# A change to a kernel

A Trainium2 kernel in Tile. Each change is traced through the code before it is run; then its result is given, and at the end why.

## The inputs

From the reference program:

~~~python
D_MODEL = 1024
BATCH = 1
SEQ = 256
DEPTH = 2
GRID_W = 64
CTX_LEN = 256
HEAD_DIM = 64
BLOCK = 128
ROPE_BASE = 10000.0
EPS = 1e-6
NEG_INF = -1e30
CONV_DIM = 512
CONV_WIDTH = 31
WIN_HEADS = 8
WIN_KV_HEADS = 2
WINDOW = 128
RET_HEADS = 4
RET_QK_DIM = 64
RET_V_DIM = 128
RET_CHUNK = 128
GLB_HEADS = 8
GLB_KV_HEADS = 2
N_BRANCH = 4
BRANCH_DIM = 512
D_FF = 2816
FFN_CONV_WIDTH = 3
IN_SIZES = (2 * CONV_DIM,
            WIN_HEADS * HEAD_DIM, WIN_KV_HEADS * HEAD_DIM, WIN_KV_HEADS * HEAD_DIM,
            RET_HEADS * RET_QK_DIM, RET_HEADS * RET_QK_DIM, RET_HEADS * RET_V_DIM, RET_HEADS * RET_V_DIM,
            GLB_HEADS * HEAD_DIM, GLB_KV_HEADS * HEAD_DIM, GLB_KV_HEADS * HEAD_DIM,
            N_BRANCH * D_MODEL)
IN_DIM = sum(IN_SIZES)
IN_OFFSETS = tuple(int(v) for v in np.cumsum(IN_SIZES)[:-1])
kernel_name = "hybrid_gated_branch_diffusion_trunk"
_first_inputs = setup_inputs
_narrow_inputs = setup_inputs
~~~

The reference program's inputs, by name, type and shape:

~~~text
x: float32 [1, 256, 1024]
c: float32 [1, 1024]
ctx: float32 [1, 256, 1024]
c_ctx: float32 [1024]
ada_w: float32 [2, 1024, 6144]
ada_b: float32 [2, 6144]
norm_g: float32 [2, 4, 1024]
w_in: float32 [2, 1024, 8192]
a_dw: float32 [2, 31, 512]
a_dw_b: float32 [2, 512]
a_ln_g: float32 [2, 512]
a_ln_b: float32 [2, 512]
b_sink: float32 [2, 8]
c_decay_logit: float32 [2, 2, 4]
c_gn_g: float32 [2, 512]
d_qn_g: float32 [2, 64]
d_kn_g: float32 [2, 64]
w_br: float32 [2, 4, 512, 1024]
w_o: float32 [2, 1024, 1024]
f_up: float32 [2, 1024, 5632]
f_dw: float32 [2, 3, 5632]
f_dw_b: float32 [2, 5632]
f_down: float32 [2, 2816, 1024]
~~~

## The kernel

This version passes the check below. Parts that the changes do not touch are left out, as marked.

~~~python
from collections import deque
from contextlib import ExitStack
import concourse.bass as bass
import concourse.tile as tile
from concourse import mybir
from concourse._compat import with_exitstack
F32 = mybir.dt.float32
F32R = mybir.dt.float32r
AF = mybir.ActivationFunctionType
ALU = mybir.AluOpType
AX = mybir.AxisListType.X
D = 1024
KD = 8
T = 512
EPS = 1e-6
NPAIR = 22
FD_GROUPS = ((0, 8), (8, 8), (16, 6))
V_NORM, V_ADAB, V_ADW, V_ADB, V_ALG, V_ALB, V_FDW, V_FDB, V_END = 0, 32, 80, 204, 208, 212, 216, 348, 392
R_SINK, R_DEC, R_QN, R_KN, R_END = 0, 8, 16, 80, 144
MERGE_ORDER = (1, 3, 0, 2)
NT = 60
NRAW = 5
SIDE = 8
NW = 5
class Model:
    LAT = 0.25
    OWN = {"PE": 0.0, "DVE": 0.1, "ACT": 0.1, "POOL": 0.1, "DMA": 0.25}
    def __init__(self):
        self.clock = dict.fromkeys(("PE", "DVE", "ACT", "POOL", "DMA"), 0.0)
        self.wrote, self.read, self.before, self.by = {}, {}, {}, {}
    @staticmethod
    def span(ap):
        lo = ap.offset
        return lo, lo + sum((n - 1) * st for st, n in list(ap.ap)[1:])
    def at(self, table, ap):
        e = table.get(ap.name)
        if not e:
            return 0.0
        lo, hi = self.span(ap)
        return max((t for (a, b), t in e.items() if a <= hi and lo <= b), default=0.0)
    def ready(self, ap):
        return self.at(self.wrote, ap) + self.LAT
    def last(self, name):
        return max([0.0, *self.wrote.get(name, {}).values(), *self.read.get(name, {}).values()])
# ... lines 45 to 55 left out
        done = end + (2.0 if eng == "DMA" else 0.0)
# ... lines 57 to 61 left out
def _size(ap):
    n = 1
    for x in ap.shape[1:]:
        n *= x
    return n
class Engine:
    def __init__(self, model, engine, name):
        self.m, self.e, self.n = model, engine, name
# ... lines 70 to 108 left out
class Flow:
    STREAMS = (("chain", 3.0), ("chain2", 3.0), ("pv", 2.0), ("main", 1.5), ("aux", 1.5), ("fill", 1.0))
    def __init__(self, model):
        self.m = model
        self.post = []
        self.q = {s: deque() for s, _ in self.STREAMS}
        self.wait = {}
        self.weights = None
        self.idle_work = deque()
    def now(self):
        return self.m.clock["PE"]
    def add(self, stream, *gens):
        self.q[stream].extend(gens)
    def after(self, gen):
        self.step(gen)
        if gen in self.wait:
            self.post.append(gen)
    def step(self, gen):
        try:
            self.wait[gen] = next(gen) or ()
            return True
        except StopIteration:
            self.wait.pop(gen, None)
            return False
    def there(self, gen, slack=0.1):
        t = self.now() + slack
        return all((x() if callable(x) else self.m.ready(x) <= t) for x in self.wait.get(gen, ()))
    def behind(self, us):
        t = self.now() + us
        return max(self.m.clock["DVE"], self.m.clock["ACT"]) > t
# ... lines 139 to 155 left out
    def until(self, cond):
        n = 0
        while not cond():
# ... lines 159 to 168 left out
            self.m.clock["PE"] += 0.1
    def drain(self, *streams):
        self.until(lambda: not any(self.q[s] for s in streams))
    def flush(self):
        self.until(lambda: not self.post)
# ... lines 174 to 193 left out
):
    nc = tc.nc
    PSUM = bass.MemoryType.PSUM
    model = Model()
    act, dve, pool, pe, dma = (
        Engine(model, e, n)
        for e, n in ((nc.scalar, "ACT"), (nc.vector, "DVE"), (nc.gpsimd, "POOL"), (nc.tensor, "PE"), (nc.sync, "DMA"))
    )
    flow = Flow(model)
    ctx.enter_context(tc.manual_schedule())
    const = ctx.enter_context(tc.tile_pool(name="const", bufs=1))
    wp = ctx.enter_context(tc.tile_pool(name="wp", bufs=2))
    tp = ctx.enter_context(tc.tile_pool(name="tp", bufs=1))
    sp = ctx.enter_context(tc.tile_pool(name="sp", bufs=4))
    psp = ctx.enter_context(tc.tile_pool(name="psp", bufs=1, space=PSUM))
    order = {}
    def turn(t, tag, bufs):
        h = order.setdefault(tag, [])
        if len(h) >= bufs:
            model.before[t.name] = h[-bufs]
        h.append(t.name)
        return t
    def tmp(name, dt=F32):
        return tp.tile([128, 512], dt, tag="t", name=name, bufs=NT)
    def tmps(count, name, width, dt=F32):
        if width == 512:
            return [tmp(name, dt) for _ in range(count)]
        r = []
        for _ in range(count // 2):
            t = tmp(name, dt)
            r += [t[:, 0:256], t[:, 256:512]]
        return r
    def half_tmp(name):
        return turn(tp.tile([128, 256], F32, tag="q", name=name, bufs=4), "q", 4)
    def small(n, name, bufs=4):
        return sp.tile([128, n], F32, tag=f"{name}{n}", name=name, bufs=bufs)
    CAP = {"m": 4, "s": 4, "t": 2, "v": 1}
    used = dict.fromkeys(CAP, 0)
    bank_of, freed = {}, deque()
    def avail(tag, n=1):
        return lambda: used[tag] + n <= CAP[tag] and sum(used.values()) + n <= (8 if tag == "m" else SIDE)
    def bank(tag, name):
        if not avail(tag)():
            flow.until(avail(tag))
        used[tag] += 1
        t = psp.tile([128, 512], F32, tag="p", name=name, bufs=8)
        if len(bank_of) + len(freed) >= 8:
            model.before[t.name] = freed.popleft()
        bank_of[t.name] = tag
        return t
    def free(t):
        used[bank_of.pop(t.name)] -= 1
        freed.append(t.name)
    cT = const.tile([128, KD, 2], F32, name="cT")
    cst_sb = const.tile([128, 640], F32, name="cst_sb")
    vec_sb = const.tile([128, 2, V_END], F32, name="vec_sb")
    row_sb = const.tile([128, 2, R_END], F32, name="row_sb")
# ... lines 251 to 255 left out
    def load_x():
        xs[:] = [[], []]
        for s in range(2):
            for k in range(0, KD, 2):
                t = tmp("xs")
                dma.dma_start(out=t, in_=x_t[:, s, k:k + 2].rearrange("p k t -> p (k t)"))
                xs[s] += [t[:, 0:256], t[:, 256:512]]
    load_x()
    ident = cst_sb[:, 0:128]
    CC = cst_sb[:, 384:512].rearrange("p (t d) -> p t d", t=2)
    SS = cst_sb[:, 512:640].rearrange("p (t d) -> p t d", t=2)
    identr = const.tile([128, 128], F32R, name="identr")
    masks = const.tile([128, 2, 128], F32R, name="masks")
    ones = const.tile([128, 1], F32, name="ones")
    mhalf = const.tile([128, 16], F32, name="mhalf")
    cS = const.tile([128, KD, 32], F32, name="cS")
    cth = const.tile([128, KD, 2], F32, name="cth")
    hh, hl = [None] * KD, [None] * KD
    ada = const.tile([128, 48, 2], F32, name="ada")
    gain = const.tile([128, 4, KD, 2], F32, name="gain")
    ada_next = const.tile([128, 16, 2], F32, name="ada_next")
    gain_next = const.tile([128, KD, 2], F32, name="gain_next")
    lgs, hdws, hlgs, nsinks, tabs = [], [], [], [], []
    def layer_tables(l):
        row = lambda off, n: row_sb[:, l, off:off + n]
        lg = const.tile([128, 8], F32, name=f"lg{l}")
        lt = const.tile([128, 8], F32, name=f"lt{l}")
# ... lines 283 to 288 left out
        ns = const.tile([128, 8], F32, name=f"nsink{l}")
# ... lines 290 to 292 left out
        for nm, off in (("q", R_QN), ("k", R_KN)):
            ct = const.tile([128, 2, 64], F32, name=f"cc{nm}{l}")
            stb = const.tile([128, 2, 64], F32, name=f"ss{nm}{l}")
# ... lines 296 to 304 left out
        hdw = const.tile([128, 124], F32, name=f"hdw{l}")
        dve.tensor_scalar(out=hdw, in0=vec_sb[:, l, V_ADW:V_ADW + 124], scalar1=0.5, scalar2=None, op0=ALU.mult)
        hdws.append(hdw)
        hlg = const.tile([128, 8], F32, name=f"hlg{l}")
        dve.tensor_scalar(out=hlg, in0=vec_sb[:, l, V_ALG:V_ALG + 8], scalar1=0.5, scalar2=None, op0=ALU.mult)
        hlgs.append(hlg)
    def finish_decays():
        for lg, lt, dec in lgs:
            act.activation(out=lt, in_=lt, func=AF.Ln)
        for lg, lt, dec in lgs:
            dve.scalar_tensor_tensor(out=lg, in0=dec, scalar=0.0, in1=lt, op0=ALU.min, op1=ALU.subtract)
# ... lines 316 to 326 left out
    def high(src, hi, scale=None):
        if scale is None:
            act.copy(hi, src)
        else:
            act.activation(out=hi, in_=src, func=AF.Copy, scale=scale)
    def low(src, hi, lo, scale=None):
        if scale is None:
            dve.tensor_tensor(out=lo, in0=src, in1=hi.bitcast(F32), op=ALU.subtract)
        else:
            dve.scalar_tensor_tensor(
                out=lo, in0=src, scalar=scale, in1=hi.bitcast(F32), op0=ALU.mult, op1=ALU.subtract
            )
    def mm3(ps, sh, sl, mh, ml, start, stop):
        pe.matmul(ps, sh, mh, start=start, stop=False)
        pe.matmul(ps, sh, ml, start=False, stop=False)
        pe.matmul(ps, sl, mh, start=False, stop=stop)
    def chunks(ps_w, rh, rl, cs, nk, c0=0, pre=None):
        for k in range(nk):
            if pre:
                pre(k)
            for ps, w in ps_w:
                mm3(ps[:, cs], w[0][:, k, c0:c0 + 128], w[1][:, k, c0:c0 + 128], rh(k)[:, cs], rl(k)[:, cs],
                    k == 0, k == nk - 1)
                flow.poll()
    def rsqrt(out_, in_, n):
        pool.tensor_tensor(out=out_, in0=in_, in1=mhalf[:, :n], op=ALU.pow)
    def half(s):
        return slice(256 * s, 256 * s + 256)
    H = lambda k: hh[k]
    L = lambda k: hl[k]
    def plan_layer(l):
        full = l == 0
        tmg = lambda g: [(w_tm[l, g, i], 1024) for i in range(4)]
        fm = lambda c: [(w_fm[l, c], 1024)]
        a = []
        for c in range(4):
            a += fm(8 + c) + fm(4 + c)
        c_ = [p for c in range(4) for p in fm(c)] + tmg(3) + tmg(4)
        p = (tmg(1) + tmg(0) + a if full else a + tmg(1) + tmg(0)) + tmg(2)
        for n_, i in enumerate(MERGE_ORDER):
            if n_ == 2:
                p += c_
            for q in range(4):
                p += fm(12 + 8 * i + 2 * q) + [(w_br[l, i, q], 1024)] + fm(12 + 8 * i + 2 * q + 1)
        p += [(w_o[l, c], 1024) for c in range(8)]
        for gi, (p0, nk) in enumerate(FD_GROUPS):
            for k in range(nk):
                p += [(f_up[l, 2 * (p0 + k)], 1024), (f_up[l, 2 * (p0 + k) + 1], 1024)]
                if gi and k == 1:
                    p += [(f_d8[l, gi - 1, c], 1024) for c in range(8)]
        p += [(f_d6[l, c], 768) for c in range(8)]
        return p
    plan = plan_layer(0) + plan_layer(1)
    raws, ready = {}, {}
    pos = {"dma": 0, "split": 0, "take": 0, "live": 0}
    def w_dma():
        j = pos["dma"]
        if j < len(plan):
            pos["dma"] += 1
            src, m = plan[j]
            raws[j] = turn(wp.tile([128, 1024], F32, tag="raw", name="raw", bufs=NRAW), "raw", NRAW)
            dma.dma_start(out=raws[j][:, :m], in_=src.rearrange("p k n -> p (k n)"))
    def split_gen():
        for j, (_, m) in enumerate(plan):
            yield (lambda: pos["live"] < NW and j in raws,)
            yield (raws[j],)
            pos["live"] += 1
            hi = turn(wp.tile([128, 1024], F32R, tag="wh", name="wh", bufs=NW), "wh", NW)
            lo = turn(wp.tile([128, 1024], F32R, tag="wl", name="wl", bufs=NW), "wl", NW)
# ... lines 396 to 409 left out
    def split_step():
        did = False
        for _ in range(2):
            if splitter in flow.wait and flow.there(splitter, 0.3):
                flow.step(splitter)
                did = True
        return did
    flow.weights = split_step
    def take(k):
        j = pos["take"]
        pos["take"] += 1
        flow.until(lambda: pos["split"] > j)
        m = plan[j][1]
        return [t[:, :m].rearrange("p (k n) -> p k n", k=k) for t in ready.pop(j)]
    def drop():
        pos["live"] -= 1
    def ada_load(l, j):
        r = []
        for k in range(KD):
            t = tmp("adw")
            dma.dma_start(out=t, in_=ada_w[l, j, k])
            r.append(t)
        return r
    ada_done = set()
    def ada_gen(l, j, raw, nxt=False):
# ... lines 435 to 457 left out
        kind, hf = divmod(j, 2)
        idx = {1: 0, 2: 1, 4: 2, 5: 3}.get(kind)
        if idx is not None:
            ks = slice(4 * hf, 4 * hf + 4)
# ... lines 462 to 468 left out
    def ada_stream(l, js, nxt=False):
        for j in js:
            raw = ada_load(l, j)
            yield from ada_gen(l, j, raw, nxt)
    def ada_need(l, *js):
        return lambda: all((l, j) in ada_done for j in js)
    def norm_row(S):
        yield (avail("s"), S)
        b = bank("s", "nrm")
        for j in range(2):
            pe.matmul(b[:, 256 + j:257 + j], S[:, 128 * j:128 * j + 128], ones, start=True, stop=True)
        v = small(2, "nv")
        dve.tensor_scalar(out=v, in0=b[:, 256:258], scalar1=1.0 / D, scalar2=EPS, op0=ALU.mult, op1=ALU.add)
# ... lines 482 to 484 left out
        for j in range(2):
            pe.matmul(
                b[:, 128 * j:128 * j + 128], r[:, j:j + 1].to_broadcast([128, 128]), ident, start=True, stop=True
            )
        return b
    def add_sq(S, src, first):
        if first:
            act.activation(out=S, in_=src, func=AF.Square)
        else:
            q = half_tmp("q")
            act.activation(out=q, in_=src, func=AF.Square)
            dve.tensor_tensor(out=S, in0=S, in1=q, op=ALU.add)
    def new_S(name):
        return tp.tile([128, 256], F32, tag="S", name=name, bufs=4)
    hready = set()
    def need(k, segs):
        flow.until(lambda: all((s, k) in hready for s in segs))
    def modulate(which, s, b, ks=range(KD), nxt=False):
        sh0 = (0, 24)[which]
        A, G = (ada_next, gain_next) if nxt else (ada, gain[:, (0, 2)[which]])
        R = b[:, 0:256]
        prev = None
        def rest(k, t):
            dve.scalar_tensor_tensor(
                out=hl[k][:, half(s)], in0=t, scalar=A[:, sh0 + k, s:s + 1], in1=hh[k][:, half(s)].bitcast(F32),
                op0=ALU.add, op1=ALU.subtract,
            )
            hready.add((s, k))
# ... lines 513 to 526 left out
    def residual(which, s, ys, b, Sx=None, out_dma=False):
        R = b[:, 0:256]
        prev = None
        def add(k, t):
            dve.tensor_tensor(out=xs[s][k], in0=xs[s][k], in1=t, op=ALU.add)
            if Sx is not None:
                add_sq(Sx, xs[s][k], k == 0)
            if out_dma:
                dma.dma_start(out=out[k], in_=xs[s][k])
# ... lines 536 to 546 left out
    def norm_chain(l, which, s, ys, S):
        nxt = which == 1
        yield (ada_need(l, 4, 5) if which == 0 else ada_need(l, 10, 11),)
        b = yield from norm_row(S)
        Sx = new_S("Sx")
        yield
        yield from residual(which, s, ys, b, Sx)
        free(b)
        b = yield from norm_row(Sx)
        yield (ada_need(l + 1, 0, 1, 2, 3) if nxt else ada_need(l, 6, 7, 8, 9),)
        yield from modulate(0 if nxt else 1, s, b, nxt=nxt)
        free(b)
    def hv(ap, nh):
        return ap.rearrange("p (h d) -> p h d", h=nh)
    def rope(dst, tmp2, src, cc, ss, lead):
        lead = (slice(None),) * lead
        dve.tensor_tensor(out=dst, in0=src, in1=cc, op=ALU.mult)
        for a, b in ((0, 32), (32, 0)):
            ia, ib = lead + (slice(a, a + 32),), lead + (slice(b, b + 32),)
            dve.tensor_tensor(out=tmp2[ia], in0=src[ib], in1=ss[ia], op=ALU.mult)
        dve.tensor_tensor(out=dst, in0=dst, in1=tmp2, op=ALU.add)
    def k_gen(l, br, st):
        yield (lambda: st["kv_there"] == 4,)
        kv = st["kv"]
        yield kv
        st["KT"] = [tmp("KT", F32R) for _ in range(4)]
        kds = []
        for p in range(2):
            kk = tmp("k0")
            k4 = kk[:, 0:256].rearrange("p (t h d) -> p t h d", t=2, h=2)
            kp = kv[p].rearrange("p (t c) -> p t c", t=2)[:, :, 0:128]
            src = kp.rearrange("p t (h d) -> p t h d", h=2)
            if br == "D":
                act.activation(out=kk[:, 256:512].rearrange("p (t d) -> p t d", t=2),
                               in_=kp, func=AF.Square)
                yield (kk,)
                v, r = small(4, "hv"), small(4, "hr")
                dve.tensor_reduce(out=v, in_=hv(kk[:, 256:512], 4), axis=AX, op=ALU.add)
                dve.tensor_scalar(out=v, in0=v, scalar1=1.0 / 64, scalar2=EPS, op0=ALU.mult, op1=ALU.add)
                rsqrt(r, v, 4)
                yield (r,)
                dst = kk[:, 256:512].rearrange("p (t h d) -> p t h d", t=2, h=2)
                rb = r.rearrange("p (t h) -> p t h", t=2).unsqueeze(3).to_broadcast([128, 2, 2, 64])
                dve.tensor_tensor(out=dst, in0=src, in1=rb, op=ALU.mult)
                src = dst
            if p == 0:
                k2 = tmp("k2")
                cc, ss = st["ktab"]
                b4 = lambda t: t.unsqueeze(2).to_broadcast([128, 2, 2, 64])
                rope(k4, k2[:, 0:256].rearrange("p (t h d) -> p t h d", t=2, h=2), src, b4(cc), b4(ss), 3)
                src = k4
            elif br == "D":
                g = row_sb[:, l, R_KN:R_KN + 64].unsqueeze(1).unsqueeze(1).to_broadcast([128, 2, 2, 64])
                dve.tensor_tensor(out=k4, in0=src, in1=g, op=ALU.mult)
                src = k4
            yield (kk,)
            for t in range(2):
                kd = tmp("kd", F32R).rearrange("p (g a b d) -> p g a b d", g=2, a=2, b=2)
                rb = src[:, t].unsqueeze(2).to_broadcast([128, 2, 2, 64])
                act.copy(kd[:, :, 0], rb)
                yield (kd[:, :, 0],)
                dve.tensor_tensor(out=kd[:, :, 1], in0=rb, in1=kd[:, :, 0].bitcast(F32), op=ALU.subtract)
                kds.append(kd)
                yield
        for tt, kd in enumerate(kds):
            yield (avail("t"), kd)
            pt = bank("t", "ktp")
            for g in range(2):
                for a in range(2):
                    i = (2 * g + a) * 128
                    pe.transpose(
                        pt[:, i:i + 128], kd[:, g, a].rearrange("p b d -> p (b d)").bitcast(F32), ident
                    )
            yield (pt,)
            for i in range(4):
                act.copy(st["KT"][i][:, 128 * tt:128 * tt + 128], pt[:, 128 * i:128 * i + 128])
            free(pt)
        st["keys"] = True
# ... lines 625 to 677 left out
    def pv_gen(br, st, s, c, P):
        g = c // 2
        nk = 4 if s == 0 else 2
        off = 128 + 64 * g
        pv = None
        PT = {}
        def prod(kc):
            kt = kc + (0 if s == 0 else 2)
            for i in range(2):
                pe.matmul(
                    pv[64 * i:64 * i + 64, 0:256],
                    st["kv"][kt // 2][:, 256 * (kt % 2) + off:256 * (kt % 2) + off + 64],
                    PT[kc][:, 256 * i:256 * i + 256], start=(kc == 0), stop=(kc == nk - 1),
                )
        for kc in range(nk):
# ... lines 693 to 698 left out
            if kc:
                if pv is None:
                    yield (avail("v"), PT[kc - 1])
                    pv = bank("v", "pv")
                else:
                    yield (PT[kc - 1],)
# ... lines 705 to 711 left out
        prod(nk - 1)
        yield (pv,)
        yh, yl = st["yh"][c][:, half(s)], st["yl"][c][:, half(s)]
        high(pv[:, 0:256], yh)
        yield (yh,)
        low(pv[:, 0:256], yh, yl)
        free(pv)
    def attn_gen(br, st, segs):
        st["yh"] = tmps(4, "yh", 256 * len(segs), F32R)
        st["yl"] = tmps(4, "yl", 256 * len(segs), F32R)
        for s in segs:
            yield (lambda: st.get("keys") and (2 * s + 1, 1) in st["QT"],)
            nk = 4 if s == 0 else 2
            kw, k0 = 128 * nk, (0 if s == 0 else 256)
            for c in range(4):
                g = c // 2
                yield (lambda: len(flow.q["pv"]) < 2,)
                P = {}
                for q in range(2):
# ... lines 731 to 735 left out
                    for i in range(2):
                        h = 2 * c + i
                        sc = scs[i]
                        lhs = st["QT"][tt, h // 4][:, (h % 4) * 128:(h % 4) * 128 + 128]
                        last = not (br == "B" and s == 0)
                        pe.matmul(sc, lhs, st["KT"][2 * g][:, k0:k0 + kw], start=True, stop=False)
                        pe.matmul(sc, lhs, st["KT"][2 * g + 1][:, k0:k0 + kw], start=False, stop=last)
                        if not last:
                            b0 = 128 if q == 0 else 0
                            pe.matmul(sc[:, b0:b0 + 128], identr, masks[:, q, :], start=False, stop=True)
                    yield tuple(scs)
                    nm, nb = small(2, "nm"), small(2, "nb")
                    if s == 0:
                        for i in range(2):
                            dve.tensor_reduce(out=nm[:, i:i + 1], in_=scs[i], axis=AX, op=ALU.max, negate=True)
                    else:
                        dve.tensor_reduce(
                            out=nm, in_=banks[0].rearrange("p (h k) -> p h k", h=2), axis=AX, op=ALU.max, negate=True
                        )
                    if br == "B":
# ... lines 756 to 776 left out
                    dve.reciprocal(out=rs, in_=sm)
                    for i in range(2):
                        P[q, i] = ps_[i]
                        if model.clock["ACT"] + 0.4 < model.clock["DVE"]:
                            act.activation(out=ps_[i], in_=ps_[i], func=AF.Copy, scale=rs[:, i:i + 1])
                        else:
                            dve.tensor_scalar(
                                out=ps_[i], in0=ps_[i], scalar1=rs[:, i:i + 1], scalar2=None, op0=ALU.mult
                            )
                gen = pv_gen(br, st, s, c, P)
                flow.step(gen)
                flow.add("pv", gen)
        yield (lambda: not flow.q["pv"],)
        st["QT"].clear()
        del st["KT"]
    def layer(l, segs):
        full = len(segs) == 2
        n = len(segs)
        Tq = 256 * n
        cols = slice(0, Tq)
        qts = list(range(2 * n))
        lg, hdw, hlg = lgs[l][0], hdws[l], hlgs[l]
        def vcol(off, i=0):
            return vec_sb[:, l, off + i:off + i + 1]
        def seg3(t):
            return t[:, cols].rearrange("p (s t) -> p s t", s=n)
        def pair_tmp(lst, m, name, dt=F32):
            if lst[m] is None:
                lst[m - m % 2:m - m % 2 + 2] = tmps(2, name, Tq, dt)
            return lst[m]
        def tm_group(tts, evac, pre=None):
            ps = {}
            for k2 in range(4):
                wh, wl = take(2)
                for k in (2 * k2, 2 * k2 + 1):
                    if pre:
                        pre(k)
                    for tt in tts:
                        if k == 0:
                            ps[tt] = bank("m", "tm")
                        s = slice(128 * tt, 128 * tt + 128)
                        mm3(ps[tt], hh[k][:, s], hl[k][:, s], wh[:, k % 2, :], wl[:, k % 2, :], k == 0, k == KD - 1)
                        if k == KD - 1:
                            flow.after(evac(tt, ps[tt]))
                        flow.poll()
                drop()
        def to_sbuf(dst):
            def f(tt, ps):
                yield (ps,)
                t = tmp("tmo")
                act.copy(t, ps)
                free(ps)
                dst[tt] = t
            return f
        stB = {"QT": {}, "Q": {}, "ktab": (CC, SS), "qtab": (CC, SS), "nsink": nsinks[l], "kv_there": 0}
        stD = {"QT": {}, "Q": {}, "ktab": tabs[l]["k"], "qtab": tabs[l]["q"], "kv_there": 0}
        stA, stC = {}, {}
        def evac_kv(tt, ps):
            yield (ps,)
            for i, st in enumerate((stB, stD)):
                kv = st.setdefault("kv", [])
                if tt % 2 == 0:
                    kv.append(tmp("kv"))
                c = 256 * (tt % 2)
                act.copy(kv[tt // 2][:, c:c + 256], ps[:, 256 * i:256 * i + 256])
                st["kv_there"] += 1
            free(ps)
        zp, co = {}, {}
        def gate_a(c, pg, pa, box):
# ... lines 846 to 856 left out
            zp[c] = z
        def proj_a(pre=None):
            for c in range(4):
                pg, pa = bank("m", "pg"), bank("m", "pa")
                box = []
                w = take(8)
                if pre and c == 0:
                    w2 = take(8)
                    chunks([(pg, w), (pa, w2)], H, L, cols, KD, pre=pre)
                    drop()
                    drop()
                    flow.after(gate_a(c, pg, pa, box))
                else:
                    chunks([(pg, w)], H, L, cols, KD)
                    drop()
                    flow.after(gate_a(c, pg, pa, box))
                    w = take(8)
                    chunks([(pa, w)], H, L, cols, KD)
                    drop()
                box.append(1)
        def conv_gen(c0):
            cs = (c0, c0 + 1)
            yield (lambda: all(c in zp for c in cs),)
            yield tuple(zp[c] for c in cs)
            for c in cs:
                co[c] = tmp("co")
                act.activation(
                    out=co[c][:, cols], in_=zp[c][:, cols], func=AF.Identity, scale=hdw[:, 60 + c:61 + c],
                    bias=vcol(V_ADB, c),
                )
            yield tuple(co[c] for c in cs)
            for j in range(31):
                if j == 15:
                    continue
                a, b = max(15 - j, 0), max(j - 15, 0)
                for c in cs:
                    dve.scalar_tensor_tensor(
                        out=seg3(co[c])[:, :, a:256 - b], in0=seg3(zp[c])[:, :, b:256 - a],
                        scalar=hdw[:, 4 * j + c:4 * j + c + 1], in1=seg3(co[c])[:, :, a:256 - b],
                        op0=ALU.mult, op1=ALU.add,
                    )
                yield
            for c in cs:
                del zp[c]
        def conv_norm_gen():
            nt = len(qts)
            mv = sp.tile([128, 4, 2], F32, tag="amv", name="amv", bufs=1)
            for tt in qts:
                yield (avail("t"), *(co[c] for c in range(4)))
                pt = bank("t", "atp")
                for c in range(4):
                    pe.transpose(pt[:, c * 128:(c + 1) * 128], co[c][:, tt * 128:(tt + 1) * 128], ident)
                yield (pt,)
                bs = sp.tile([128, 6], F32, tag="abs", name="abs", bufs=2)
                dve.bn_stats(out=bs, in_=pt)
                dve.bn_aggr(out=mv[:, tt, :], in_=bs)
                free(pt)
            ve = sp.tile([128, 4], F32, tag="ave", name="ave", bufs=1)
            dve.tensor_scalar(out=ve[:, :nt], in0=mv[:, :nt, 1], scalar1=EPS, scalar2=None, op0=ALU.add)
            rr = sp.tile([128, 4, 2], F32, tag="arr", name="arr", bufs=1)
            rsqrt(rr[:, :nt, 0], ve[:, :nt], nt)
            yield (rr,)
            dve.tensor_tensor(out=rr[:, :nt, 1], in0=rr[:, :nt, 0], in1=mv[:, :nt, 0], op=ALU.mult)
            stA["yh"] = tmps(4, "yAh", Tq, F32R)
            stA["yl"] = tmps(4, "yAl", Tq, F32R)
            for i in range(2):
                yield (avail("t"), rr)
                b = bank("t", "abc")
                for tt in qts:
                    pe.matmul(
                        b[:, tt * 128:(tt + 1) * 128], rr[:, tt, i:i + 1].to_broadcast([128, 128]), ident,
                        start=True, stop=True,
                    )
                yield (b,)
                for c in range(4):
                    dve.tensor_tensor(
                        out=co[c][:, cols], in0=co[c][:, cols], in1=b[:, cols], op=(ALU.mult, ALU.subtract)[i]
                    )
                    if c == 1:
                        yield
                free(b)
            for c in range(4):
                th, v = tmp("ath"), tmp("av")
                t = co.pop(c)
                act.activation(
                    out=th[:, cols], in_=t[:, cols], func=AF.Tanh, scale=hlg[:, c:c + 1], bias=hlg[:, 4 + c:5 + c]
                )
                act.activation(
                    out=v[:, cols], in_=t[:, cols], func=AF.Identity, scale=vcol(V_ALG, c), bias=vcol(V_ALB, c)
                )
                yield (th, v)
                dve.scalar_tensor_tensor(
                    out=v[:, cols], in0=th[:, cols], scalar=1.0, in1=v[:, cols], op0=ALU.add, op1=ALU.mult
                )
                yield (v,)
                high(v[:, cols], stA["yh"][c][:, cols], scale=0.5)
                yield (stA["yh"][c],)
                low(v[:, cols], stA["yh"][c][:, cols], stA["yl"][c][:, cols], scale=0.5)
        CQ, CK, CV, CG = {}, {}, {}, {}
        cst_c = {}
        def proj_c():
            for u in range(4):
                dst, a = ((CQ, u) if u < 2 else (CK, u - 2))
                cw = cols if u < 2 else slice(0, T)
                p = bank("m", "cqk")
                chunks([(p, take(8))], H, L, cw, KD)
                drop()
                def ev(dst, a, p, cw):
                    yield (p,)
                    t = tmp("CQK")
                    act.copy(t[:, cw], p[:, cw])
                    free(p)
                    dst[a] = t
                flow.after(ev(dst, a, p, cw))
            tm_group(range(4), to_sbuf(CV))
            gn_sb = tmp("gn")
            dma.dma_start(out=gn_sb, in_=gn[l])
            cst_c["d"] = [tmp("dist") for _ in range(4)]
            for i in range(4):
                dma.dma_start(out=cst_c["d"][i], in_=dist[:, i])
            def evac_cg(tt, ps):
                yield (ps,)
                th = tmp("cth")
                act.activation(out=th, in_=ps, func=AF.Tanh, scale=0.5)
                yield (th,)
                g = tmp("CG")
                dve.scalar_tensor_tensor(out=g, in0=th, scalar=1.0, in1=ps, op0=ALU.add, op1=ALU.mult)
                free(ps)
                dve.tensor_tensor(out=g, in0=g, in1=gn_sb, op=ALU.mult)
                CG[tt] = g
            tm_group(qts, evac_cg)
        def ret_gen():
            dt_ = cst_c["d"]
            yield (*dt_, lambda: len(CG) == len(qts))
            stC["yh"], stC["yl"] = [], []
            for h in range(4):
                if h % 2 == 0:
                    stC["yh"] += tmps(2, "yCh", Tq, F32R)
                    stC["yl"] += tmps(2, "yCl", Tq, F32R)
                e1, e2, e3 = tmp("E"), tmp("E"), tmp("E")
                lf, lb = lg[:, h:h + 1], lg[:, 4 + h:5 + h]
                dve.tensor_scalar(out=e1, in0=dt_[0], scalar1=lf, scalar2=None, op0=ALU.mult)
                dve.scalar_tensor_tensor(out=e1, in0=dt_[1], scalar=lb, in1=e1, op0=ALU.mult, op1=ALU.add)
                act.activation(out=e2, in_=dt_[2], func=AF.Exp, scale=lf)
                act.activation(out=e3, in_=dt_[3], func=AF.Exp, scale=lb)
                yield (e1, e3)
                act.activation(out=e1, in_=e1, func=AF.Exp)
                dve.tensor_tensor(out=e2, in0=e2, in1=e3, op=ALU.add)
# ... lines 1005 to 1008 left out
                r = slice(64 * (h % 2), 64 * (h % 2) + 64)
                q, k = CQ[h // 2], CK[h // 2]
                scD = {}
                for s in segs:
                    for kind, js in ((("ll", (0, 1)), ("cl", (2, 3))) if s == 0 else (("cc", (2, 3)),)):
                        yield (avail("s"), q, k)
                        b = bank("s", "csc")
                        for i, j in enumerate(js):
                            pe.matmul(
                                b[:, 256 * i:256 * i + 256], k[r, 128 * j:128 * j + 128], q[r, half(s)],
                                start=True, stop=True,
                            )
                        yield (b,)
# ... lines 1022 to 1029 left out
                hs = slice(128 * h, 128 * h + 128)
                for tt in qts:
                    s, qq = divmod(tt, 2)
                    src = ([("ll", 0, 0), ("ll", 1, 1), ("cl", 0, 2), ("cl", 1, 3)] if s == 0
                           else [("cc", 0, 2), ("cc", 1, 3)])
                    yield tuple(scD[kind] for kind, _, _ in src)
                    for i, (kind, jc, kt) in enumerate(src):
                        a = 256 * jc + 128 * qq
                        pe.matmul(
                            o[:, 128 * tt:128 * tt + 128], scD[kind][:, a:a + 128], CV[kt][:, hs],
                            start=(i == 0), stop=(i == len(src) - 1),
                        )
                yield (o,)
                nt = len(qts)
                bs = sp.tile([128, 4, 6], F32, tag="cbs", name="cbs", bufs=2)
                mv = sp.tile([128, 4, 2], F32, tag="cmv", name="cmv", bufs=2)
                ve, rr = small(4, "cve", 2), small(4, "crr", 2)
                for tt in qts:
                    dve.bn_stats(out=bs[:, tt, :], in_=o[:, 128 * tt:128 * tt + 128])
                    dve.bn_aggr(out=mv[:, tt, :], in_=bs[:, tt, :])
# ... lines 1050 to 1052 left out
                y = tmp("cy")
                for tt in qts:
                    ts = slice(128 * tt, 128 * tt + 128)
                    dve.tensor_scalar(
                        out=y[:, ts], in0=o[:, ts], scalar1=mv[:, tt, 0:1], scalar2=rr[:, tt:tt + 1],
                        op0=ALU.subtract, op1=ALU.mult,
                    )
                    dve.tensor_tensor(out=y[:, ts], in0=y[:, ts], in1=CG[tt][:, hs], op=ALU.mult)
                free(o)
                yield (avail("t"), y)
                pt = bank("t", "cyt")
                for tt in qts:
                    pe.transpose(pt[:, 128 * tt:128 * tt + 128], y[:, 128 * tt:128 * tt + 128], ident)
                yield (pt,)
                yh = stC["yh"][h][:, cols]
                high(pt[:, cols], yh, scale=0.5)
                yield (yh,)
                low(pt[:, cols], yh, stC["yl"][h][:, cols], scale=0.5)
                free(pt)
            for d_ in (CQ, CK, CV, CG, cst_c):
                d_.clear()
        acc, acch, accl = [None] * KD, [None] * KD, [None] * KD
        def combine(m, pg, pb, box, first, last):
            yield (pg,)
            th = tmp("mth")
            act.activation(out=th[:, cols], in_=pg[:, cols], func=AF.Tanh, scale=0.5)
            free(pg)
            yield (lambda: box,)
            yield (th, pb)
            o = pair_tmp(acc, m, "acc") if first else th
            dve.scalar_tensor_tensor(
                out=o[:, cols], in0=th[:, cols], scalar=1.0, in1=pb[:, cols], op0=ALU.add, op1=ALU.mult
            )
            free(pb)
            if not first:
                dve.tensor_tensor(out=acc[m][:, cols], in0=acc[m][:, cols], in1=th[:, cols], op=ALU.add)
            if last:
                yield (acc[m][:, cols],)
                ah, al = pair_tmp(acch, m, "ah", F32R), pair_tmp(accl, m, "al", F32R)
                high(acc[m][:, cols], ah[:, cols], scale=0.5)
                yield (ah[:, cols],)
                low(acc[m][:, cols], ah[:, cols], al[:, cols], scale=0.5)
        def merge(st, first=False, last=False, there=None):
            wb = None
            for m in range(KD):
                pg, pb = bank("m", "mg"), bank("m", "mb")
                box = []
                chunks([(pg, take(8))], H, L, cols, KD)
                drop()
                flow.after(combine(m, pg, pb, box, first, last))
                if m % 2 == 0:
                    wb = take(4)
                if there and m == 0:
                    flow.until(there)
                chunks([(pb, wb)], lambda k: st["yh"][k], lambda k: st["yl"][k], cols, 4, c0=128 * (m % 2))
                if m % 2:
                    drop()
                box.append(1)
            st.clear()
        def project(which, rh, rl, nk, ys, first, last):
            tail = 3 if last and full else 0
            end = last and l == 1 and which == 1
            Ss = {s: new_S("Sy") for s in segs} if last else {}
            got = {s: 0 for s in segs}
            def ev(m, p, cs, ss):
                yield (p,)
                pair_tmp(ys, m, "ys")
                if first:
                    act.copy(ys[m][:, cs], p[:, cs])
                else:
# ... lines 1123 to 1129 left out
            def chain(s):
                yield (lambda: got[s] == KD,)
                if end:
                    b = yield from norm_row(Ss[s])
                    yield
                    yield from residual(1, s, ys, b, out_dma=True)
                    free(b)
                else:
                    yield from norm_chain(l, which, s, ys, Ss[s])
            if last:
                hready.clear()
                hh[:], hl[:] = [None] * KD, [None] * KD
                for s in segs:
                    flow.add(("chain", "chain2")[s], chain(s))
            held = []
            for m in range(KD):
                p = bank("m", "op")
                w = take(nk)
                cs, ss = (cols, segs) if m < KD - tail else (half(0), segs[:1])
                chunks([(p, w)], rh, rl, cs, nk)
                flow.after(ev(m, p, cs, ss))
# ... lines 1151 to 1154 left out
            for m, w in held:
                p = bank("m", "op")
                chunks([(p, w)], rh, rl, half(1), nk)
                drop()
                flow.after(ev(m, p, half(1), segs[1:]))
        gh, gl = [None] * NPAIR, [None] * NPAIR
        def fw(j, c):
            i = V_FDW + 44 * j + c
            return vec_sb[:, l, i:i + 1]
        def conv_center(v, p, c):
            act.activation(out=v[:, cols], in_=p[:, cols], func=AF.Identity, scale=fw(1, c), bias=vcol(V_FDB, c))
        def conv_sides(v, p, c):
            for j, a, b in ((0, 1, 0), (2, 0, 1)):
                dve.scalar_tensor_tensor(
                    out=seg3(v)[:, :, a:a + 255], in0=seg3(p)[:, :, b:b + 255], scalar=fw(j, c),
                    in1=seg3(v)[:, :, a:a + 255], op0=ALU.mult, op1=ALU.add,
                )
# ... lines 1172 to 1200 left out
        def up_pair(p, banks=None, ws=None, cs=cols, pre=None):
            pa, pb = banks or (bank("m", "fa"), bank("m", "fb"))
            box = []
            if pre and not ws:
                chunks([(pa, take(8)), (pb, take(8))], H, L, cs, KD, pre=pre)
                drop()
# ... lines 1207 to 1213 left out
            box.append(1)
        def down(gi, ys):
            p0, nk = FD_GROUPS[gi]
            rh = lambda k: gh[p0 + k]
            def rl(k):
                return gl[p0 + k]
            flow.until(lambda: all(p in up_done for p in range(p0, p0 + nk - 1)))
            flow.until(lambda: p0 + nk - 1 in up_done)
            project(1, rh, rl, nk, ys, gi == 0, gi == 2)
            for k in range(nk):
                gh[p0 + k] = gl[p0 + k] = None
        qg = lambda br, st: [q_gen(l, br, st, (2 * s, 2 * s + 1)) for s in segs]
        def go(stream, *gens):
            for g in gens:
                flow.add(stream, g)
        if full:
            tm_group(range(4), evac_kv, pre=lambda k: need(k, (0, 1)))
            go("aux", k_gen(l, "B", stB))
            tm_group(qts, to_sbuf(stB["Q"]))
        else:
            proj_a(pre=lambda k: need(k, (0,)))
            go("fill", conv_gen(0), conv_gen(2))
            tm_group(range(4), evac_kv, pre=lambda k: need(k, (0, 1)))
            go("aux", k_gen(l, "B", stB))
            tm_group(qts, to_sbuf(stB["Q"]))
        go("aux", *qg("B", stB), k_gen(l, "D", stD))
        go("main", attn_gen("B", stB, segs))
        if full:
            proj_a()
        tm_group(qts, to_sbuf(stD["Q"]))
        flow.drain("aux", "main", "pv")
        go("aux", *qg("D", stD))
        go("main", attn_gen("D", stD, segs))
        merge(stB, first=True)
        flow.drain("aux", "main", "pv")
        if full:
            go("fill", conv_gen(0), conv_gen(2))
        go("fill", conv_norm_gen())
        merge(stD)
        proj_c()
        go("main", ret_gen())
        merge(stA, there=lambda: not flow.q["fill"])
        flow.drain("main")
        go("aux", ada_stream(l, range(4, 10) if l == 0 else (6, 7, 8)))
        merge(stC, last=True)
        flow.drain("aux")
        if l == 0:
            load_x()
        js = (10, 11) if l == 0 else (9, 10, 11)
        for j in js:
            flow.idle_work.append(ada_gen(l, j, ada_load(l, j)))
        flow.flush()
        ys = [None] * KD
        project(0, lambda k: acch[k], lambda k: accl[k], KD, ys, True, True)
        if full:
            banks = [bank("m", "f0") for _ in range(4)]
            ws = [take(8) for _ in range(4)]
# ... lines 1271 to 1277 left out
        if l == 0:
            go("aux", ada_stream(1, (0, 2, 1, 3), nxt=True))
        ys = [None] * KD
        for gi, (p0, nk) in enumerate(FD_GROUPS):
            for p in range(p0, p0 + nk):
                if p > 1:
                    up_pair(p)
                if gi and p == p0 + 1:
                    down(gi - 1, ys)
        flow.drain("aux")
        if l == 0:
            for j in (4, 5):
# ... lines 1290 to 1293 left out
        else:
            flow.drain("chain")
    raw0 = {j: ada_load(0, j) for j in (0, 2)}
    for _ in range(2):
        w_dma()
    raw0.update({j: ada_load(0, j) for j in (1, 3)})
    for _ in range(NRAW - 2):
# ... lines 1301 to 1305 left out
    def start_chain(s):
        b = yield from norm_row(S0[s])
        yield (ada_need(0, 0, 2),)
        yield from modulate(0, s, b, range(0, 4))
        yield (ada_need(0, 1, 3),)
        yield from modulate(0, s, b, range(4, 8))
        free(b)
    for j in (0, 2, 1, 3):
        flow.add("main", ada_gen(0, j, raw0.pop(j)))
    flow.add("chain", start_chain(0))
    flow.add("chain2", start_chain(1))
    layer(0, [0, 1])
    layer(1, [0])
_ARGS = ["x_t", "c_t", "vec", "rows", "gn", "cst", "dist", "ada_w", "w_fm", "w_tm", "w_br", "w_o", "f_up", "f_d8",
         "f_d6"]
def _layout(inp):
# ... lines 1322 to 1324 left out
    A = {}
    def feat(v):
        return v.reshape(v.shape[:-1] + (-1, 128))
# ... lines 1328 to 1364 left out
    ii = np.arange(256)[None, None, :]
    A["dist"] = np.stack(
        [np.maximum(ii - jj, 0), np.maximum(jj - ii, 0), ii + 256 - jj, 256 - ii + jj], axis=1
    ).reshape(128, 4, 512).astype(f)
    def units(w, n):
        k, c = w.shape[-2:]
        w = w.reshape(w.shape[:-2] + (k // 128, 128, c // n, n))
        return np.moveaxis(w, (-2, -3), (-4, -3))
# ... lines 1373 to 1389 left out
def kernel(**inputs):
# ... lines 1391 to 1398 left out
    for name in _ARGS:
        a = arrs[name]
        arrays[f"in_{name}"] = a
        args.append(nc.dram_tensor(f"in_{name}", a.shape, _mybir.dt.from_np(a.dtype), kind="ExternalInput").ap())
    args.append(nc.dram_tensor("out_x", (8, 128, 256), F32, kind="ExternalOutput").ap())
# ... lines 1404 to 1409 left out
~~~

## The check

Each version is built for the chip and then run in the instruction-level simulator with its race detector on. The run must end, and the outputs must be finite and agree with the reference within bounds. A version can fail by a data race, a semaphore race, a deadlock, NaN or inf, wrong values, a read of memory that it has not written, or a refusal by the build. The simulator fills memory that was never written with NaN and refuses most reads of bytes that still belong to an earlier tile. Tile gives a tile its slot at its first write; tiles of one tag take their slots in the order in which the code first writes them, while other ready work may be reordered; a deadlock over slots is found when the kernel is built. The race detector takes semaphore waits and drains, with what follows from them, as order. Queue order serves between TensorE's matmuls and transposes, except in the row-tile case below; on another engine it does not order a compute instruction's write after an earlier compute instruction's read, whatever the distance. It also counts as data races, when nothing orders them, two engines on one PSUM bank and 32-partition quadrant, reads included; two matmuls from different row tiles of one tiling mode into one bank and quadrant; and two Pool instructions in which different Q7 cores both read or both write the same 16 partitions, the cores being counted from each operand's start partition. A wait on an engine's compute instruction covers its earlier compute instructions. Most reads of SBUF or PSUM bytes last written under another tensor's name are refused, padding included.

## Change 1, to the kernel above

~~~diff
--- before.py
+++ after.py
@@ -362,9 +362,9 @@
         for c in range(4):
             a += fm(8 + c) + fm(4 + c)
         c_ = [p for c in range(4) for p in fm(c)] + tmg(3) + tmg(4)
-        p = (tmg(1) + tmg(0) + a if full else a + tmg(1) + tmg(0)) + tmg(2)
+        p = tmg(1) + tmg(0) + a + tmg(2) if full else a + tmg(1) + tmg(0) + tmg(2) + c_
         for n_, i in enumerate(MERGE_ORDER):
-            if n_ == 2:
+            if n_ == 2 and full:
                 p += c_
             for q in range(4):
                 p += fm(12 + 8 * i + 2 * q) + [(w_br[l, i, q], 1024)] + fm(12 + 8 * i + 2 * q + 1)
@@ -789,6 +789,7 @@
         yield (lambda: not flow.q["pv"],)
         st["QT"].clear()
         del st["KT"]
+        st["done"] = True
     def layer(l, segs):
         full = len(segs) == 2
         n = len(segs)
@@ -1226,32 +1227,39 @@
         def go(stream, *gens):
             for g in gens:
                 flow.add(stream, g)
+        conv = (conv_gen(0), conv_gen(2), conv_norm_gen())
         if full:
             tm_group(range(4), evac_kv, pre=lambda k: need(k, (0, 1)))
             go("aux", k_gen(l, "B", stB))
             tm_group(qts, to_sbuf(stB["Q"]))
+            go("aux", *qg("B", stB), k_gen(l, "D", stD))
+            go("main", attn_gen("B", stB, segs))
+            proj_a()
+            go("fill", *conv)
+            tm_group(qts, to_sbuf(stD["Q"]))
+            flow.drain("aux", "main", "pv")
+            go("aux", *qg("D", stD))
+            go("main", attn_gen("D", stD, segs))
+            merge(stB, first=True)
+            flow.drain("aux", "main", "pv")
+            merge(stD)
+            proj_c()
+            go("main", ret_gen())
         else:
             proj_a(pre=lambda k: need(k, (0,)))
-            go("fill", conv_gen(0), conv_gen(2))
+            go("fill", *conv)
             tm_group(range(4), evac_kv, pre=lambda k: need(k, (0, 1)))
             go("aux", k_gen(l, "B", stB))
             tm_group(qts, to_sbuf(stB["Q"]))
-        go("aux", *qg("B", stB), k_gen(l, "D", stD))
-        go("main", attn_gen("B", stB, segs))
-        if full:
-            proj_a()
-        tm_group(qts, to_sbuf(stD["Q"]))
-        flow.drain("aux", "main", "pv")
-        go("aux", *qg("D", stD))
-        go("main", attn_gen("D", stD, segs))
-        merge(stB, first=True)
-        flow.drain("aux", "main", "pv")
-        if full:
-            go("fill", conv_gen(0), conv_gen(2))
-        go("fill", conv_norm_gen())
-        merge(stD)
-        proj_c()
-        go("main", ret_gen())
+            go("aux", *qg("B", stB), k_gen(l, "D", stD))
+            go("main", attn_gen("B", stB, segs))
+            tm_group(qts, to_sbuf(stD["Q"]))
+            go("aux", *qg("D", stD))
+            go("main", attn_gen("D", stD, segs))
+            proj_c()
+            go("main", ret_gen())
+            merge(stB, first=True, there=lambda: stB.get("done"))
+            merge(stD, there=lambda: stD.get("done"))
         merge(stA, there=lambda: not flow.q["fill"])
         flow.drain("main")
         go("aux", ada_stream(l, range(4, 10) if l == 0 else (6, 7, 8)))
~~~

### Trace

1. The diff, hunk by hunk.
- `plan_layer`: for layer 1 the twelve `c_` weights move from before the third merge to just after `tmg(2)`. Layer 0 keeps its order. Raw/wh/wl rings are touched.
- `attn_gen`: a Python flag `st["done"] = True` is added at the end.
- `layer`, full: `conv_gen(0)`, `conv_gen(2)` and `conv_norm_gen()` enter "fill" right after `proj_a`, formerly after the second drain. Tag "t" and the "t" banks are touched.
- `layer`, not full: all three conv generators enter "fill" early. Both `flow.drain("aux","main","pv")` calls go. `proj_c` and `ret_gen` come before `merge(stB)` and `merge(stD)`, which get `there=`.

2. Weight order, layer 0. Plan: tmg(1), tmg(0), a, tmg(2), merge 1, merge 3, c_, merge 0, merge 2. Code: `evac_kv` group, Q of B, `proj_a`, Q of D, merge B, merge D, `proj_c`, merge A, merge C. These match.

3. Weight order, layer 1. Plan: a (8), tmg(1), tmg(0), tmg(2) (4 each), c_ (4+4+4), then the merges. Code: `proj_a` takes 8, then three `tm_group` calls take 12, `proj_c` takes 4 with `take(8)` and 8 with `take(2)`, then merges B, D, A, C. `MERGE_ORDER = (1, 3, 0, 2)` fits. No weight is swapped.

4. Can the new `there` stall at emission? In `merge`, m = 0 takes pg's weight, drops it, takes `wb`, then runs `flow.until(there)`. Held: pg (perhaps freed by `combine`) and pb, at most 2 "m" banks. `SIDE = 8` leaves 6 for "s", "t" and "v", while attention needs score banks (cap 4, total bounded) plus one "t" and one "v". Waiting on "main" and "pv" needs no weights. `done` is set before `st.clear()` in the same merge. Nothing circular is visible at emission level; the body of `poll` is partly left out.

5. Are the values read by the moved code still there? `proj_c` reads `hh`/`hl`, which stand until `project` replaces them. `need(k, (0, 1))` in the `evac_kv` group precedes it, so segment 1 is ready for CK and CV. `ret_gen` reads `cst_c["d"]`, set inside `proj_c` before the generator first steps, and "main" runs it after both attentions. `co` is built from `zp` under `all(c in zp ...)`. `stA["yh"]` is read only after `not flow.q["fill"]`. No early read is found.

6. PSUM and scalar tiles. Bank use goes through `avail`; `psp` has 8 buffers and the sum is bounded by 8. "amv", "ave" and "arr" have `bufs=1` but one generator per layer. "hv4"/"hr4" users stay in "aux", ahead of one another. These close.

7. Tag "t": `tmp` has `bufs=NT`, 60 slots, and unlike banks or weights nothing in `tmp` counts live tiles. `tmp` returns a tile whether or not 60 are live. If a first write comes when 60 tiles still have accesses later in the emitted order, the write waits for instructions behind it. Does the moved `proj_c` make that happen? The removed drains used to bound this.

8. Standing set in layer 1. `hh` and `hl` are 8 tiles each, since each holds both halves (`hh[k][:, half(s)]`, and CK uses `slice(0, T)`): 16. `xs[0]` is needed by the layer-1 residual: four 512-wide tiles. `xs[1]` is dead after layer 0's chain. Sum: 20.

9. Attention sets in layer 1, segs [0]. `kv`: 2 per branch, 4. `st["KT"] = [tmp("KT", F32R) for _ in range(4)]`: 4 per branch, both made early since `k_gen` D is in the first "aux" batch: 8. QT keys are (tt, h // 4), for tt 0, 1 and two halves, each indexed up to column 512: 4 per branch. Before the change the D ones came only after the B attention drained. Now `go("aux", *qg("D", stD))` follows directly after the `tm_group`, with no drain, so both can live: 8. y of B: `tmps(4, "yh", 256)` gives 2 tiles, and as many for yl: 4.

10. P tiles. With s = 0 each `ps_[i]` covers `kw = 512` keys, four per c. `len(flow.q["pv"]) < 2` allows one pending pair of heads beside the one being made: up to 8. PT tiles hold 512 columns, two or so at a time: 2. The allocating lines are left out; their widths follow from `kw` and from `PT[kc][:, 256 * i:256 * i + 256]`.

11. Conv set. `zp` and `co`: at least 4 tiles once `proj_a` is done, 6 while a pair is converted. There are 30 taps × 4 channels on VectorE, each (256+58)/0.96 ≈ 0.33 µs, about 40 µs, so conv runs beside attention as filler. Later `conv_norm_gen` adds stA's 2+2 tiles with th and v while `co` drains.

12. C set from `proj_c`: CQ 2, CK 2, CV 4, gn 1, dist 4, CG 2 = 15. All but gn wait for `ret_gen`, which stands behind `attn_gen` D in "main". Before the change, both attentions were drained first, so KT, QT, P and PT were gone when these 15 arrived.

13. A middle point: CQ and CK made, attention B still running. 20 + kv 4 + KT 8 + QT 8 + yB 4 + P 8 + PT 2 + conv 4 + C 4 = 62. CV adds up to 4 more. That is above 60.

14. A later point: end of `proj_c`, attention B finished, D running. 20 + kvD 2 + KT 4 + QT 4 + yB 4 + yD 4 + P 8 + PT 2 + conv 4 + C 14 = 66. yB must stay, because `merge(stB)` now comes after. Early in D, yD is not all written: 62 to 64. Again above 60.

15. Does attention end before `proj_c` does? That would undo step 14. `proj_c` holds twelve weights; at 3 matmuls per k the four fm units (CQ at N = 256, CK at N = 512) are about 16 µs, the CV group about 21 µs, CG about 10 µs. Two attentions are 32 tiles of 512 columns, each with a VectorE reduce (above 0.6 µs), a scaling, an ACT Exp (above 0.6 µs) and PT copies, while VectorE also carries conv's 40 µs. VectorE alone has around 90 µs. Attention D therefore very probably outlasts `proj_c`; the new `there=lambda: stB.get("done")` itself allows for that. The polling policy is left out, so this is likely and not proved.

16. Layer 0 with conv moved. During attention D and merge B the standing set is 16 h, KT 4, kv 2, QT 4 to 8, yB 8, a growing yD (to 8) and acc (to 8), P 8, PT 2. That is already near 60 with `zp` 4. Now `conv_norm_gen` may add stA's 8 tiles of Tq = 512 in this phase, where it formerly ran with merge D. This is a second place of overrun.

17. Could an overrun be harmless? A late-freed slot costs only time if its release is emitted earlier. In steps 13 and 14 every counted tile has a later emitted reader: KT D by D's scores, CV and dist by `ret_gen`, yB by merge B. Copies such as `act.copy(t, ps)` for CV stand on ScalarE ahead of the attention's own activations, so the waiting write blocks the instructions that would release a slot. This is a slot cycle, found at build.

18. Ranking. Weights, banks and reads close. Sixty slots of "t" in front of an estimated 62 to 66 live tiles in layer 1 is the leading fault, with layer 0 as a second chance. The doubt is in the hidden allocation lines and the interleaving. The forecast is a deadlock over slots found by the build.

Verdict before the run: it deadlocks (chance of passing: 33 in 100).

### Result

The version deadlocked.

~~~text
DeadlockException: Deadlock detected!
Tile raw_11230 (needed by I-11231, InstDMACopy from kernel.py::96) is waiting for a slot of tag 'raw' (without tag= or offset=, a tile's tag is its name) of pool 'wp' (bufs=5); all of that tag's slots are held by raw_10893, raw_10994, raw_11026, raw_11092, raw_11159.
Tile CG_11211 (needed by I-11212, InstTensorScalarPtr from kernel.py::96) is waiting for a slot of tag 't' of pool 'tp' (bufs=60); all of that tag's slots are held by CQK_10319, CQK_10360, CQK_10442, CQK_10515, KT_10408, KT_10409, KT_10410, KT_10411, P_11040, P_11041, P_11139, P_11140, QT_11144, QT_11206, co_10396, co_10398, co_9810, co_9812, cth_11169, cth_11176, dist_10951, dist_10952, dist_10953, dist_10954, gn_10949, hh_9422, hh_9427, hh_9436, hh_9442, hh_9457, hh_9472, hh_9484, hh_9490, hl_9423, hl_9428, hl_9437, hl_9443, hl_9458, hl_9473, hl_9485, hl_9491, kv_9967, kv_9969, kv_9983, kv_9 [cut]
If the tiles on a line above must be live at the same time, raise bufs= for their tag or give some of them another tag.
  line 1412, in kernel: with _tile.TileContext(nc) as tc:
~~~

## Trying a fix

Step 14 found this. `CG_11211` needs a 61st slot of tag `t` (`bufs=60`) while `QT_11206`, `KT_10411`, four P tiles and the C set hold theirs; the list is cut. The C set must follow attention D, and D's queries must follow attention B.

~~~diff
--- before.py
+++ after.py
@@ -363,7 +363,7 @@
             a += fm(8 + c) + fm(4 + c)
         c_ = [p for c in range(4) for p in fm(c)] + tmg(3) + tmg(4)
-        p = tmg(1) + tmg(0) + a + tmg(2) if full else a + tmg(1) + tmg(0) + tmg(2) + c_
+        p = (tmg(1) + tmg(0) + a if full else a + tmg(1) + tmg(0)) + tmg(2)
         for n_, i in enumerate(MERGE_ORDER):
-            if n_ == 2 and full:
+            if n_ == (2 if full else 1):
                 p += c_
             for q in range(4):
@@ -1255,10 +1255,12 @@
             go("main", attn_gen("B", stB, segs))
             tm_group(qts, to_sbuf(stD["Q"]))
+            flow.until(lambda: stB.get("done"))
             go("aux", *qg("D", stD))
             go("main", attn_gen("D", stD, segs))
+            merge(stB, first=True)
+            flow.until(lambda: stD.get("done"))
             proj_c()
             go("main", ret_gen())
-            merge(stB, first=True, there=lambda: stB.get("done"))
-            merge(stD, there=lambda: stD.get("done"))
+            merge(stD)
         merge(stA, there=lambda: not flow.q["fill"])
         flow.drain("main")
~~~

Attention D now runs beside merge B without the C set, at an estimated 57 live tiles. Retention beside merge D counts 16 h, 4 xs, 4 acc, 4 yD, up to 6 conv, 14 C and about 9 others: also 57. The plan moves `c_` between merges B and D, as the code takes it. The early `conv_norm_gen` and hidden temporaries leave a thin margin below 60, which is the main risk. It will probably pass. Chance of passing: 80 in 100.

The patched version passed the check.

The patched version passed, and the named deadlock is gone; it was not run on a chip. The patch cures it with order that may be more than needed: in layer 1 the C projections no longer overlap either attention, nor D's queries attention B. Its two waits take back much of what removing the drains allowed there. The early conv generators, and retention beside merge D, stay. Both "must" claims are choices. "Step 14 found this" is loose: `QT_11206` is younger than every P tile held, so D had not started. The estimates of 57 are unproven and rest partly on left-out lines. `tmp` still counts nothing, and the "dist" tiles are still loaded in `proj_c`, ahead of `ret_gen`.

## Why change 1 failed

The rule comes from the code and the message: `tmp` gives sixty slots of tag "t" and counts nothing. Under this kernel's `tc.manual_schedule()`, a first write with all sixty held waits for a release, and while it waits, a release emitted behind it on the same engine, or one on another engine that depends on work behind it, cannot come; if all sixty releases are of that kind, the build deadlocks. Before change 1, both `flow.drain("aux", "main", "pv")` calls ended the attentions before `proj_c()` added its tiles. The full raw ring is likely a consequence.

On a chip. The build stops while the instructions are being ordered, so no program exists and nothing reaches a chip.

The trace in hindsight. The forecast was right. Steps 7 and 12 decided it: sixty uncounted slots, with C tiles waiting for `ret_gen`.

False are step 14, "attention B finished, D running": likely B's last products were open and D's QT tiles still being made, with four P rather than 8; and step 17, where "Copies such as `act.copy(t, ps)` for CV" block: the blocked write was CG's on VectorE, I-11212. Step 13 is false as well in its "QT 8": it counts D's QT tiles when "CQ and CK made", but the only QT tiles held, QT_11144 and QT_11206, are numbered after CQK_10515 and even after dist_10954, so D's had not been made then. The build also passed that point, since CQK, dist and gn all hold slots. The sums 62 and 66 add up as written, but rest on phases no run shows.

Steps 10, 15, 16 and 17 leaned on left-out lines or guesses. Step 16's layer 0 overrun is not borne out: the patched version keeps layer 0's new order and passes. The result settles that a layer 1 overrun occurs and that weights and banks did not stop the build first.

To carry over. When a change lets phases overlap in a pool whose slots nobody counts, list the live tiles at each new first write, and look first for tiles first written early whose last reader is queued behind the overlapping work.
